# Transformer block step with adaptive norms, gated convolution, windowed attention and feed-forward

A Trainium2 kernel in Tile, and a series of changes to it. Each change is traced through the code, then its result is given.

The kernel processes 512 prompt tokens and 64 decode tokens in a feature-major layout, with 576 token columns split into the two groups of `GRP`. Most weight products are done by `kstep`, which multiplies float32r high and low parts in three matmuls per 128-row block and token group and accumulates in a two-bank `mm` tile or a one-bank `aux` tile. `split` makes the parts with a ScalarE copy and a VectorE subtraction, and most activations and parts live in the 54 slots of tag `a`. Attention and the later modulation run as generators that `tick` advances between the steps of `product`. Tile derives semaphores from tile accesses, and up to the line `pinned[0] = PIN` the TensorE wrappers also keep their calls in program order.

## The inputs

The reference program's inputs, by name, type and shape:

~~~text
x_prompt: float32 [1, 512, 1024]
x_sample: float32 [8, 8, 1024]
c_prompt: float32 [1, 1024]
c_sample: float32 [8, 1024]
state_conv: float32 [1, 8, 2, 1024]
cache_k_win: float32 [1, 8, 128, 4, 64]
cache_v_win: float32 [1, 8, 128, 4, 64]
state_ffn_conv: float32 [1, 8, 2, 2816]
norm1_g: float32 [1, 1024]
norm2_g: float32 [1, 1024]
w_ada: float32 [1, 1024, 6144]
b_ada: float32 [1, 6144]
w_in: float32 [1, 1024, 6656]
conv_w: float32 [1, 3, 1024]
w_conv_out: float32 [1, 1024, 1024]
attn_sinks: float32 [1, 16]
w_attn_out: float32 [1, 1024, 1024]
w_mix_out: float32 [1, 1024, 1024]
w_up: float32 [1, 1024, 5632]
ffn_conv_w: float32 [1, 3, 2816]
w_down: float32 [1, 2816, 1024]
final_g: float32 [1024]
~~~

## The kernel

This version passes the check below.

~~~python
from contextlib import ExitStack
import numpy as np
import concourse.bass as bass
import concourse.tile as tile
from concourse import mybir
from concourse._compat import with_exitstack
from concourse.masks import make_identity
F32 = mybir.dt.float32
F32R = mybir.dt.float32r
AF = mybir.ActivationFunctionType
ALU = mybir.AluOpType
AX = mybir.AxisListType
P = 128
D = 1024
NK = D // P
SEQ = 512
NB = 8
NT = SEQ + 64
GRP = [(0, 256), (256, 576)]
NKV = 4
HD = 64
FF = 2816
NF = FF // P
FCH = [(0, 8), (8, 16), (16, 22)]
LATE = 4
EPS = 1e-6
NEG = -1e33
A_BUFS = 54
W_BUFS = 4
PIN = False
CND, CNS, CIND, CSL, CEND = 0, 256, 768, 772, 776
def shape_constants():
    c = np.zeros((P, CEND), np.float32)
    i = np.arange(P)[:, None]
    j = np.arange(2 * P)[None, :]
    dist = P + i - j
    c[:, CND : CND + 2 * P] = np.where((dist >= 0) & (dist <= P), -dist, NEG)
    row = np.arange(P)
    b, t = row // 32, row % 8
    g = 2 * (row % 16 // 8) + row % 32 // 16
    d = P + t[:, None] - np.arange(P)[None, :]
    col = np.arange(P) - 64
    kb, kt = col // 8, col % 8
    for q in range(2):
        at = CNS + q * 2 * P
        c[:, at : at + P] = np.where(d <= P, -d, NEG)
        ok = (col >= 0)[None, :] & (kb[None, :] == 4 * q + b[:, None])
        ok = ok & (kt[None, :] <= t[:, None])
        c[:, at + P : at + 2 * P] = np.where(ok, kt[None, :] - t[:, None], NEG)
    c[row, CIND + g] = 1.0
    for h in range(NKV):
        c[:, CSL + h] = 2.0 ** (-8.0 * (4 * h + g + 1) / 16)
    return c
@with_exitstack
def step_kernel(ctx: ExitStack, tc: tile.TileContext, ins: dict, outs: list):
    nc = tc.nc
    PSUM = bass.MemoryType.PSUM
    (y_p, y_s, ncv_p, nk_p, nv_p, nff_p, ncv_s, nk_s, nv_s, nff_s) = outs
    cp = ctx.enter_context(tc.tile_pool(name="cp", bufs=1))
    ap_ = ctx.enter_context(tc.tile_pool(name="ap", bufs=A_BUFS))
    wp = ctx.enter_context(tc.tile_pool(name="wp", bufs=3))
    sp = ctx.enter_context(tc.tile_pool(name="sp", bufs=2))
    dp = ctx.enter_context(tc.tile_pool(name="dp", bufs=1, space=bass.MemoryType.DRAM))
    cnt = [0]
    pm = ctx.enter_context(tc.tile_pool(name="pm", bufs=2, space=PSUM))
    pa = ctx.enter_context(tc.tile_pool(name="pa", bufs=4, space=PSUM))
    def nm(s):
        cnt[0] += 1
        return f"{s}{cnt[0]}"
    def slot(s, dt=F32, shape=None):
        return ap_.tile(shape or [P, NT], dt, tag="a", name=nm(s))
    def mmps():
        return pm.tile([P, 1024], F32, tag="mm", name=nm("mm"))
    def aux():
        return pa.tile([P, 512], F32, tag="aux", name=nm("aux"))
    pinned = [True]
    def matmul(*args, **kwargs):
        done = nc.tensor.matmul(*args, **kwargs)
        return tc.keep_in_program_order(done) if pinned[0] else done
    def transpose(*args):
        done = nc.tensor.transpose(*args)
        return tc.keep_in_program_order(done) if pinned[0] else done
    def pf(ps):
        return ps[:, 256:832]
    def pv(t):
        return t[:, 0:512]
    def sv(t):
        return t[:, 512:576]
    def b8(t):
        return t.rearrange("p (b t) -> p b t", b=8)
    def bc(a):
        return a.unsqueeze(2).to_broadcast([P, 8, 8])
    def split(hi, lo, src):
        first = nc.scalar.activation(hi, src, AF.Copy)
        nc.vector.tensor_tensor(out=lo, in0=src, in1=hi.bitcast(F32), op=ALU.subtract)
        return first.ins
    def split_slot(src, s):
        hi, lo = slot(s + "h", F32R), slot(s + "l", F32R)
        split(hi, lo, src)
        return hi, lo
    def load_w(src, nk):
        raw = wp.tile([P, nk, P], F32, tag="raw", name=nm("raw"), bufs=W_BUFS)
        nc.sync.dma_start(raw, src)
        return raw
    def split_w(raw):
        nk = raw.shape[1]
        hi = wp.tile([P, nk, P], F32R, tag="whi", name=nm("whi"), bufs=W_BUFS)
        lo = wp.tile([P, nk, P], F32R, tag="wlo", name=nm("wlo"), bufs=W_BUFS)
        split(hi, lo, raw)
        return (lambda k: hi[:, k, :]), (lambda k: lo[:, k, :])
    def split_w_slots(raw):
        nk = raw.shape[1]
        parts = []
        for k0 in range(0, nk, 4):
            n = min(4, nk - k0)
            hi, lo = slot("wh", F32R, [P, n, P]), slot("wl", F32R, [P, n, P])
            split(hi, lo, raw[:, k0 : k0 + n, :])
            parts.append((hi, lo))
        return (lambda k: parts[k // 4][0][:, k % 4, :]), (lambda k: parts[k // 4][1][:, k % 4, :])
    def weights(src, nk):
        return split_w(load_w(src, nk))
    filler = []
    def fill(gen, rate):
        filler[:] = [gen, rate, 0.0]
    def tick():
        if filler:
            filler[2] += filler[1]
            while filler and filler[2] >= 1.0:
                filler[2] -= 1.0
                if next(filler[0], True):
                    filler.clear()
    def drain():
        while filler:
            if next(filler[0], True):
                filler.clear()
    def kstep(dst, w, xs, k, groups=(0, 1)):
        hi, lo = w
        xh, xl = xs[k]
        first, last = k == 0, k == len(xs) - 1
        for wt, x, st, sp_ in ((hi(k), xh, first, False), (hi(k), xl, False, False), (lo(k), xh, False, last)):
            for g in groups:
                matmul(dst[g], wt, x[:, GRP[g][0] : GRP[g][1]], start=st, stop=sp_)
    def halves(ps):
        return ps[:, 256:512], ps[:, 512:832]
    def product(w, xs):
        ps = mmps()
        for k in range(len(xs)):
            kstep(halves(ps), w, xs, k)
            tick()
        return pf(ps)
    def product_g(w, xs, g, bank=None):
        a = aux() if bank is None else bank
        dst = a[:, : GRP[g][1] - GRP[g][0]]
        for k in range(len(xs)):
            kstep({g: dst}, w, xs, k, (g,))
        return dst
    def kpm(w, m0, k0=0, nk=NK):
        return w[k0 * P : (k0 + nk) * P, m0 : m0 + P].rearrange("(k p) m -> p k m", p=P)
    w_in = ins["w_in"][0]
    csb = [slot("c", shape=[P, 512]) for _ in range(2)]
    for hh in range(2):
        c = slice(hh * 512, hh * 512 + 512)
        nc.vector.memset(csb[hh][:32], 0.0)
        nc.sync.dma_start(csb[hh][0:1, :], ins["c_prompt"][:, c])
        nc.sync.dma_start(csb[hh][1:9, :], ins["c_sample"][:, c])
    par = cp.tile([88, P], F32, tag="par", name="par")
    nc.gpsimd.dma_start(par[0:48, :], ins["b_ada"].rearrange("o (r c) -> (o r) c", c=P))
    nc.gpsimd.dma_start(par[48:56, :], ins["norm1_g"].rearrange("o (r c) -> (o r) c", c=P))
    nc.gpsimd.dma_start(par[56:64, :], ins["norm2_g"].rearrange("o (r c) -> (o r) c", c=P))
    nc.gpsimd.dma_start(par[64:88, :], ins["conv_w"].rearrange("o a (r c) -> (o a r) c", c=P))
    xs_tok = []
    for i in range(5):
        hv = []
        for hh in range(2):
            t = slot("x", shape=[P, 512])
            cs = slice(hh * 512, hh * 512 + 512)
            if i < 4:
                nc.sync.dma_start(t, ins["x_prompt"][0, i * P : (i + 1) * P, cs])
            else:
                nc.sync.dma_start(t[:64], ins["x_sample"].flatten_outer_dims()[:, cs])
            hv.append(t)
        xs_tok.append(hv)
    def load(dst, src):
        return tc.keep_in_program_order(nc.sync.dma_start(dst, src))
    def ada1_load(c):
        w = []
        for k2 in range(4):
            pair = []
            for base in (D, 0):
                t = slot("ad", shape=[P, 2, 256])
                at = base + 256 * c
                load(
                    t,
                    ins["w_ada"][0, k2 * 256 : k2 * 256 + 256, at : at + 256].rearrange(
                        "(k p) m -> p k m", p=P
                    ),
                )
                pair.append(t)
            w.append(pair)
        return w
    aw = [ada1_load(0)]
    wk = [wp.tile([P, NK, P], F32, tag="raw", name=nm("raw"), bufs=W_BUFS) for _ in range(2)]
    for j in range(2):
        last_load = load(wk[j], kpm(w_in, 4096 + j * P))
    for c in range(1, 4):
        aw.append(ada1_load(c))
    ident = cp.tile([P, P], F32, tag="ident", name="ident")
    make_identity(nc, ident)
    ones = cp.tile([P, P], F32, tag="ones", name="ones")
    nc.gpsimd.memset(ones, 1.0)
    mhalf = cp.tile([P, 8], F32, tag="mhalf", name="mhalf")
    nc.gpsimd.memset(mhalf, -0.5)
    csg = [slot("c", shape=[P, 512]) for _ in range(2)]
    for hh in range(2):
        silu = nc.scalar.activation(csg[hh][:32], csb[hh][:32], AF.Silu)
    cT = cp.tile([P, NK, 32], F32, tag="cT", name="cT")
    a = aux()
    for k in range(NK):
        c = (k % 4) * P
        transpose(
            a[:, k * 32 : k * 32 + 32], csg[k // 4][:32, c : c + P], ident[:32, :32]
        )
    nc.vector.tensor_copy(out=cT.rearrange("p k r -> p (k r)"), in_=a[:, :256])
    parT = cp.tile([P, 88], F32, tag="parT", name="parT")
    a = aux()
    transpose(a[:, :88], par, ident[:88, :88])
    nc.vector.tensor_copy(out=parT, in_=a[:, :88])
    modT = cp.tile([P, 48, 9], F32, tag="modT", name="modT")
    rs = cp.tile([P, 8], F32, tag="rs", name="rs")
    nc.gpsimd.memset(rs, 1.0)
    part = cp.tile([P, 2, 8], F32, tag="part1", name="part1")
    nc.gpsimd.memset(part, 0.0)
    xTt = [wp.tile([P, 4, NT], F32, tag="oh", name=nm("xT"), bufs=2) for _ in range(2)]
    xT = [xTt[k // 4][:, k % 4, :] for k in range(NK)]
    with tc.issue_after(silu.ins):
        junk = slot("junk", shape=[P, 512])
        for i in range(5):
            n = P if i < 4 else 64
            for hh in range(2):
                square = nc.scalar.activation(
                    junk[:n], xs_tok[i][hh][:n], AF.Square, accum_out=part[:n, hh, i : i + 1]
                )
    for i in range(5):
        n = P if i < 4 else 64
        for hh in range(2):
            a = aux()
            for c in range(4):
                transpose(
                    a[:, c * P : c * P + n], xs_tok[i][hh][:n, c * P : c * P + P], ident[:n, :n]
                )
            nc.vector.tensor_copy(
                out=xTt[hh][:, :, i * P : i * P + n],
                in_=a.rearrange("p (c t) -> p c t", c=4)[:, :, :n],
            )
    def rows_rsqrt(out, src, n=P):
        nc.vector.tensor_scalar(
            out=out, in0=src, scalar1=1.0 / D, scalar2=EPS, op0=ALU.mult, op1=ALU.add
        )
        nc.gpsimd.tensor_tensor(out=out, in0=out, in1=mhalf[:n, : out.shape[1]], op=ALU.pow)
    nc.vector.tensor_tensor(out=rs, in0=part[:, 0, :], in1=part[:, 1, :], op=ALU.add)
    rows_rsqrt(rs[:, :5], rs[:, :5])
    def spread(dst, r, rows):
        matmul(
            dst, r.to_broadcast([P, P]), ident[:, rows[0] : rows[1]], start=True, stop=True
        )
    def spread_group(r, g, rows=(64, P)):
        a = aux()
        for i in (0, 1) if g == 0 else (2, 3, 4):
            at = i * P - GRP[g][0]
            if i < 4:
                spread(a[:, at : at + P], r[:, i : i + 1], (0, P))
            else:
                spread(a[:, at : at + 64], r[:, 4:5], rows)
        return a[:, : GRP[g][1] - GRP[g][0]]
    def modulate(t, c0, c1, A, b_blk, k, hi, lo):
        p1 = min(c1, 512)
        scaled = nc.vector.tensor_scalar(
            out=t[:, c0:p1], in0=t[:, c0:p1], scalar1=A[:, k, 0:1], scalar2=modT[:, b_blk + k, 0:1],
            op0=ALU.mult, op1=ALU.add,
        )
        if c1 > 512:
            s4 = b8(sv(t))
            nc.gpsimd.tensor_tensor(out=s4, in0=s4, in1=bc(A[:, k, 1:9]), op=ALU.mult)
            nc.gpsimd.tensor_tensor(out=s4, in0=s4, in1=bc(modT[:, b_blk + k, 1:9]), op=ALU.add)
        return scaled.ins, split(hi[:, c0:c1], lo[:, c0:c1], t[:, c0:c1])
    def affine(out, sc_blk, g_col, n):
        nc.vector.scalar_tensor_tensor(
            out=out,
            in0=modT[:, sc_blk : sc_blk + n, :],
            scalar=1.0,
            in1=parT[:, g_col : g_col + n].unsqueeze(2).to_broadcast([P, n, 9]),
            op0=ALU.add,
            op1=ALU.mult,
        )
    A1 = cp.tile([P, NK, 9], F32, tag="A1", name="A1")
    h = []
    kps = [mmps() for _ in range(2)]
    def normed(c):
        out = []
        for k in (2 * c, 2 * c + 1):
            t = slot("xn")
            for g, (c0, c1) in enumerate(GRP):
                nc.vector.tensor_tensor(
                    out=t[:, c0:c1], in0=R[g], in1=xT[k][:, c0:c1], op=ALU.mult
                )
            out.append(t)
        return out
    def ada1_step(c, k2):
        if k2 == 0:
            ada1_ps.append(aux())
        for k in (2 * k2, 2 * k2 + 1):
            for j in range(4):
                matmul(
                    ada1_ps[c][32 * j : 32 * j + 32, :P],
                    cT[:, k, :],
                    aw[c][k2][j // 2][:, k % 2, (j % 2) * P : (j % 2) * P + P],
                    start=(k == 0),
                    stop=(k == NK - 1),
                )
    def ada1_row(c):
        row = slot("row", shape=[P, P])
        return row, nc.scalar.copy(row, ada1_ps[c][:, :P]).ins
    ada1_ps = []
    def h_chunk(c, row, xn):
        a = aux()
        transpose(a[:, :P], row, ident)
        src = a[:, :P].rearrange("p (x c r) -> p x c r", x=2, c=2)
        for x, b0 in ((0, 8 + 2 * c), (1, 2 * c)):
            nc.vector.tensor_tensor(
                out=modT[:, b0 : b0 + 2, :],
                in0=src[:, x, :, 0:9],
                in1=parT[:, b0 : b0 + 2].unsqueeze(2).to_broadcast([P, 2, 9]),
                op=ALU.add,
            )
        affine(A1[:, 2 * c : 2 * c + 2, :], 8 + 2 * c, 48 + 2 * c, 2)
        for k in (2 * c, 2 * c + 1):
            hi, lo = slot("hh", F32R), slot("hl", F32R)
            done = modulate(xn[k - 2 * c], 0, NT, A1, 0, k, hi, lo)
            h.append((hi, lo))
        return done
    for k2 in range(4):
        ada1_step(0, k2)
    row, copied = ada1_row(0)
    R = [spread_group(rs, g, (0, 64)) for g in range(2)]
    h_scaled, h_ready = h_chunk(0, row, normed(0))
    with tc.issue_after(copied), tc.issue_after(h_scaled):
        wk = [split_w(w) for w in wk]
    for k2 in range(4):
        ada1_step(1, k2)
    for c in range(4):
        if c < 3:
            row, _ = ada1_row(c + 1)
            xn = normed(c + 1)
        hk = h + [None] * (NK - len(h))
        for x in range(4):
            kstep(halves(kps[x % 2]), wk[x % 2], hk, 2 * c + x // 2)
            if x == 0 and c < 3:
                _, h_ready = h_chunk(c + 1, row, xn)
            if c < 2:
                ada1_step(c + 2, x)
    pinned[0] = PIN
    xT_dram = dp.tile([2, P, 4, NT], F32, name="xT_dram")
    for x in range(2):
        for y in range(2):
            c = slice(2 * y, 2 * y + 2)
            tc.keep_in_program_order(nc.gpsimd.dma_start(xT_dram[x, :, c], xTt[x][:, c]))
    kT = []
    for j in range(2):
        t = slot("kT")
        nc.scalar.copy(t, pf(kps[j]))
        kT.append(t)
    wv = []
    with tc.issue_after(last_load.ins):
        raws = []
        for kk in range(2):
            raw = wp.tile([P, 4, 256], F32, tag="raw", name=nm("raw"), bufs=W_BUFS)
            load(raw, w_in[kk * 512 : kk * 512 + 512, 4352:4608].rearrange("(k p) m -> p k m", p=P))
            raws.append(raw)
    for raw in raws:
        hi = wp.tile([P, 4, 256], F32R, tag="whi", name=nm("whi"), bufs=W_BUFS)
        lo = wp.tile([P, 4, 256], F32R, tag="wlo", name=nm("wlo"), bufs=W_BUFS)
        with tc.issue_after(h_ready):
            split(hi, lo, raw)
        wv.append((hi, lo))
    V = [slot("V", shape=[P, 2, 256]) for _ in range(3)]
    def vt(i):
        return V[i // 2][:, i % 2, :]
    def tok_cols(t, i):
        at = i * P if i < 4 else NT - P
        return t[:, at : at + P]
    for i in range(5):
        ps = aux()
        for k in range(NK):
            whi, wlo = (x[:, k % 4, :] for x in wv[k // 4])
            hh, hl = (tok_cols(x, i) for x in h[k])
            matmul(ps[:, :256], hh, whi, start=(k == 0), stop=False)
            matmul(ps[:, :256], hh, wlo, start=False, stop=False)
            matmul(ps[:, :256], hl, whi, start=False, stop=(k == NK - 1))
        nc.scalar.copy(vt(i), ps[:, :256])
    nvs = nv_s[0].rearrange("b w h d -> b w (h d)")
    nks = nk_s[0].rearrange("b w h d -> b w (h d)")
    nc.gpsimd.dma_start(nv_p[0, 0].rearrange("w h d -> w (h d)"), vt(3))
    nc.gpsimd.dma_start(nvs[:, 120:128, :], vt(4)[64:128, :])
    for i in (3, 4):
        a = aux()
        for j in range(2):
            transpose(a[:, j * P : j * P + P], tok_cols(kT[j], i), ident)
        t = slot("kout", shape=[P, 256])
        nc.scalar.copy(t, a[:, :256])
        if i == 3:
            nc.gpsimd.dma_start(nk_p[0, 0].rearrange("w h d -> w (h d)"), t)
        else:
            nc.gpsimd.dma_start(nks[:, 120:128, :], t[64:128, :])
    HALF = (slice(0, 64), slice(64, 128))
    KS, QS = {}, {}
    qS = slot("qS", shape=[P, 2, 2, 4, 2, 2, 8])
    qX = slot("qX", shape=[P, 2, 2, 4, 2, 8])
    def key_parts(hd):
        mine, other = HALF[hd % 2], HALF[1 - hd % 2]
        kh, kl = slot("kh", F32R, [P, 512]), slot("kl", F32R, [P, 512])
        split(kh[mine], kl[mine], pv(kT[hd // 2])[mine])
        for x in (kh, kl):
            nc.sync.dma_start(x[other].bitcast(F32), x[mine].bitcast(F32))
        KS[hd] = kh, kl
    def queries(t):
        ps = product(weights(kpm(w_in, 3072 + t * P), NK), h)
        low = slot("low", F32R, [P, 512])
        hd, g2 = t // 2, t % 2
        qq = [slot("q", F32R, [P, 512]) for _ in range(2)]
        for par in range(2):
            nc.scalar.activation(qq[par][HALF[par]], pv(ps)[HALF[par]], AF.Copy, scale=HD**-0.5)
        for par in range(2):
            q, mine, other = qq[par], HALF[par], HALF[1 - par]
            nc.vector.scalar_tensor_tensor(
                out=low[mine], in0=pv(ps)[mine], scalar=HD**-0.5, in1=q[mine].bitcast(F32),
                op0=ALU.mult, op1=ALU.subtract,
            )
            nc.sync.dma_start(q[other].bitcast(F32), low[mine].bitcast(F32))
            QS[4 * hd + 2 * g2 + par] = q
            dst = qS[:, hd // 2, :, :, par, g2, :] if par == hd % 2 else qX[:, hd // 2, :, :, g2, :]
            nc.vector.tensor_scalar(
                out=dst[mine], in0=sv(ps)[mine].rearrange("p (q b t) -> p q b t", q=2, b=4),
                scalar1=HD**-0.5, scalar2=None, op0=ALU.mult,
            )
        if g2 == 1:
            par = 1 - hd % 2
            for q in range(2):
                nc.sync.dma_start(
                    qS[HALF[1 - par], hd // 2, q, :, par, :, :].rearrange("p b g t -> p b (g t)"),
                    qX[HALF[par], hd // 2, q].rearrange("p b g t -> p b (g t)"),
                )
    key_parts(0)
    for t in range(2):
        queries(t)
    con = slot("con", shape=[P, 520])
    nc.sync.dma_start(con[:, 0:256], ins["consts"][:, CND : CND + 256])
    nd = con[:, 0:256]
    con2 = slot("con2", shape=[P, 520])
    nc.sync.dma_start(con2, ins["consts"][:, CNS:CEND])
    nds = con2[:, 0:512].rearrange("p (q c) -> p q c", q=2)
    ind = con2[:, 512:516]
    slo = con2[:, 516:520]
    snk = cp.tile([P, 16], F32, tag="snk", name="snk")
    nc.sync.dma_start(snk, ins["attn_sinks"][0, :].partition_broadcast(P))
    nsnk = cp.tile([P, 16], F32, tag="nsnk", name="nsnk")
    nc.vector.tensor_scalar(out=nsnk, in0=snk, scalar1=-1.0, scalar2=None, op0=ALU.mult)
    snks = cp.tile([P, 4], F32, tag="snks", name="snks")
    sel = cp.tile([P, 4, 4], F32, tag="sel", name="sel")
    nc.vector.tensor_tensor(
        out=sel,
        in0=snk.rearrange("p (h g) -> p h g", h=4),
        in1=ind.unsqueeze(1).to_broadcast([P, 4, 4]),
        op=ALU.mult,
    )
    nc.vector.reduce_sum(out=snks, in_=sel, axis=AX.X)
    nsnks = cp.tile([P, 4], F32, tag="nsnks", name="nsnks")
    nc.vector.tensor_scalar(out=nsnks, in0=snks, scalar1=-1.0, scalar2=None, op0=ALU.mult)
    par2 = cp.tile([66, P], F32, tag="par2", name="par2")
    nc.sync.dma_start(par2, ins["ffn_conv_w"].rearrange("o a (r c) -> (o a r) c", c=P))
    par2T = cp.tile([P, 66], F32, tag="par2T", name="par2T")
    a = aux()
    transpose(a[:, :66], par2, ident[:66, :66])
    nc.scalar.copy(par2T, a[:, :66])
    def state_in(src, nm_, n):
        t = cp.tile([P, n, 16], F32, tag=nm_, name=nm_)
        ps = aux()
        for m0 in range(0, n, 4):
            c = min(4, n - m0)
            s = slot("st", shape=[P, 512])
            nc.sync.dma_start(
                s[:16, : c * P], src.rearrange("o b r c -> (o b r) c")[:, m0 * P : (m0 + c) * P]
            )
            for m in range(c):
                at = (m0 + m) * 16
                transpose(ps[:, at : at + 16], s[:16, m * P : m * P + P], ident[:16, :16])
        nc.scalar.copy(t.rearrange("p m r -> p (m r)"), ps[:, : n * 16])
        return t
    stT = state_in(ins["state_conv"], "stT", NK)
    ot = [wp.tile([P, 4, NT], F32, tag="oh", name=nm("o"), bufs=2) for _ in range(2)]
    def softmax(s, n, sinks, nsinks, w):
        nmx = sp.tile([P, n], F32, tag="nmx", name=nm("nmx"))
        for x in range(n // 2):
            nc.vector.tensor_reduce(
                out=nmx[:, 2 * x : 2 * x + 2], in_=s[x][:, :, :w], axis=AX.X, op=ALU.max, negate=True
            )
        nc.vector.tensor_tensor(out=nmx, in0=nmx, in1=nsinks, op=ALU.min)
        den = sp.tile([P, n], F32, tag="den", name=nm("den"))
        for x in range(n):
            nc.scalar.activation(
                s[x // 2][:, x % 2, :w], s[x // 2][:, x % 2, :w], AF.Exp,
                bias=nmx[:, x : x + 1], accum_out=den[:, x : x + 1],
            )
        es = sp.tile([P, n], F32, tag="es", name=nm("es"))
        nc.vector.tensor_tensor(out=es, in0=sinks, in1=nmx, op=ALU.add)
        nc.scalar.activation(es, es, AF.Exp)
        nc.vector.tensor_tensor(out=den, in0=den, in1=es, op=ALU.add)
        nc.vector.reciprocal(out=den, in_=den)
        for x in range(n):
            nc.vector.tensor_scalar(
                out=s[x // 2][:, x % 2, :w], in0=s[x // 2][:, x % 2, :w],
                scalar1=den[:, x : x + 1], scalar2=None, op0=ALU.mult,
            )
    def decode_scores(q, s, cV):
        kTc = []
        for x in (2 * q, 2 * q + 1):
            raw = slot("ck", shape=[P, 2, 256])
            nc.sync.dma_start(
                raw, ins["cache_k_win"][0, 2 * x : 2 * x + 2].rearrange("b w h d -> w b (h d)")
            )
            v = slot("cV", shape=[P, 2, 256])
            nc.sync.dma_start(
                v, ins["cache_v_win"][0, 2 * x : 2 * x + 2].rearrange("b w h d -> w b (h d)")
            )
            cV.append(v)
            a = aux()
            for b in range(2):
                for j in range(2):
                    at = (b * 2 + j) * P
                    transpose(a[:, at : at + P], raw[:, b, j * P : j * P + P], ident)
            t = slot("kTc", shape=[P, 2, 2, P])
            nc.scalar.copy(t.rearrange("p b j w -> p (b j w)"), a)
            kTc.append(t)
            yield False
        s += [slot("s", shape=[P, 2, 256]) for _ in range(2)]
        S = [aux() for _ in range(2)]
        for j in range(2):
            at = j * 256
            lhs = qS[:, j, q].rearrange("p b x g t -> p (b x g t)")
            for b in range(4):
                for hf in range(2):
                    matmul(
                        S[hf][32 * b : 32 * b + 32, at : at + P],
                        lhs[HALF[hf], 32 * b : 32 * b + 32],
                        kTc[b // 2][HALF[hf], b % 2, j, :],
                        start=True, stop=True,
                    )
            for hf in range(2):
                matmul(
                    S[hf][:, at + P : at + 2 * P], lhs[HALF[hf]], tok_cols(kT[j][HALF[hf]], 4),
                    start=True, stop=True,
                )
            for hf in range(2):
                hd = 2 * j + hf
                nc.vector.scalar_tensor_tensor(
                    out=s[j][:, hf, :], in0=nds[:, q, :], scalar=slo[:, hd : hd + 1],
                    in1=S[hf][:, at : at + 256], op0=ALU.mult, op1=ALU.add,
                )
            yield False
        softmax(s, 4, snks, nsnks, 256)
        yield False
    def decode_values(q, s, cV):
        pt = []
        for kt in range(2):
            a = aux()
            for hd in range(4):
                transpose(
                    a[:, hd * P : hd * P + P], s[hd // 2][:, hd % 2, kt * P : kt * P + P], ident
                )
            t = slot("pt", shape=[P, 512])
            nc.scalar.copy(t, a)
            pt.append(t)
            yield False
        yield False
        c = slice(512 + 32 * q, 512 + 32 * q + 32)
        for j in range(2):
            O = aux()
            matmul(O, vt(4)[:, j * P : j * P + P], pt[1], start=True, stop=False)
            p4 = pt[0].rearrange("p (h b r) -> p h b r", h=4, b=4)
            o4 = O.rearrange("p (h b r) -> p h b r", h=4, b=4)
            for b in range(4):
                matmul(
                    o4[:, :, b, :], cV[b // 2][:, b % 2, j * P : j * P + P], p4[:, :, b, :],
                    start=False, stop=(b == 3),
                )
            oX = slot("oX", shape=[P, 2, 32])
            for hf in range(2):
                src = O[HALF[hf]].rearrange("p (h b x g t) -> p h x g b t", h=4, b=4, x=2, g=2)
                src = src[:, 2 * j + hf]
                dst = ot[j][:, 2 * hf : 2 * hf + 2, c]
                nc.scalar.copy(
                    dst[HALF[hf]].rearrange("p g (b t) -> p g b t", b=4), src[:, hf]
                )
                nc.scalar.copy(
                    oX[HALF[hf]].rearrange("p g (b t) -> p g b t", b=4), src[:, 1 - hf]
                )
                nc.sync.dma_start(dst[HALF[1 - hf]], oX[HALF[hf]])
            yield False
    def prompt_scores(hd, i, ss, _):
        while 4 * hd + 3 not in QS:
            yield False
        w = 256 if i else P
        k0 = (i - 1) * P if i else 0
        ss += [slot("s", shape=[P, 2, 256]) for _ in range(2)]
        kh, kl = (x[:, k0 : k0 + 256] for x in KS[hd])
        for x in range(2):
            S = aux()
            for e in range(2):
                q = QS[4 * hd + 2 * x + e][:, i * P : i * P + P]
                dst = S[:, e * 256 : e * 256 + 256]
                matmul(dst, q, kh, start=True, stop=False)
                matmul(dst, q, kl, start=False, stop=True)
            for e in range(2):
                nc.vector.scalar_tensor_tensor(
                    out=ss[x][:, e, :w], in0=nd[:, 256 - w : 256],
                    scalar=2.0 ** (-8.0 * (4 * hd + 2 * x + e + 1) / 16),
                    in1=S[:, e * 256 : e * 256 + w], op0=ALU.mult, op1=ALU.add,
                )
            yield False
        softmax(ss, 4, snk[:, 4 * hd : 4 * hd + 4], nsnk[:, 4 * hd : 4 * hd + 4], w)
        yield False
    def prompt_values(hd, i, ss, _):
        nkt = 2 if i else 1
        pts = []
        for kt in range(nkt):
            a = aux()
            for par in range(2):
                for x in range(2):
                    at = (2 * par + x) * P
                    transpose(
                        a[:, at : at + P], ss[x][:, par, kt * P : kt * P + P], ident
                    )
            t = slot("pt", shape=[P, 512])
            nc.scalar.copy(t, a)
            pts.append(t)
            yield False
        yield False
        O = aux()
        for kt in range(nkt):
            for par in range(2):
                matmul(
                    O[HALF[par], :256],
                    vt(i - nkt + 1 + kt)[:, hd * 64 : hd * 64 + 64],
                    pts[kt][:, par * 256 : par * 256 + 256],
                    start=(kt == 0), stop=(kt == nkt - 1),
                )
            yield False
        nc.scalar.copy(
            ot[hd // 2][:, 2 * (hd % 2) : 2 * (hd % 2) + 2, i * P : i * P + P],
            O[:, :256].rearrange("p (g c) -> p g c", g=2),
        )
        yield False
    def attention():
        units = [(prompt_scores, prompt_values, (hd, i)) for hd in range(4) for i in range(4)]
        units += [(decode_scores, decode_values, (q,)) for q in range(2)]
        before = None
        for sc, va, arg in units + [(None, None, None)]:
            s, more = [], []
            if sc is not None:
                yield from sc(*arg, s, more)
            if before is not None:
                yield from before
            before = va(*arg, s, more) if va is not None else None
        yield True
    sto = cp.tile([P, NF, 18], F32, tag="sto", name="sto")
    def padded():
        t = slot("pad", shape=[P, 594])
        nc.gpsimd.memset(t[:, 0:2], 0.0)
        return t
    def b10(t):
        return t[:, 514:594].rearrange("p (b e) -> p b e", b=8)
    def conv(u, w0, w1, w2, st):
        nc.gpsimd.tensor_copy(out=b10(u)[:, :, 0:2], in_=st.rearrange("p (b e) -> p b e", b=8))
        y = slot("y", shape=[P, 594])
        nc.scalar.activation(y[:, :592], u[:, 0:592], AF.Copy, scale=w0)
        nc.vector.scalar_tensor_tensor(
            out=y[:, :592], in0=u[:, 1:593], scalar=w1, in1=y[:, :592], op0=ALU.mult, op1=ALU.add
        )
        nc.vector.scalar_tensor_tensor(
            out=y[:, :592], in0=u[:, 2:594], scalar=w2, in1=y[:, :592], op0=ALU.mult, op1=ALU.add
        )
        return y
    def conv_times(ps, y):
        t = slot("cy")
        nc.vector.tensor_tensor(out=pv(t), in0=pv(ps), in1=pv(y), op=ALU.mult)
        nc.vector.tensor_tensor(out=b8(sv(t)), in0=b8(sv(ps)), in1=b10(y)[:, :, 0:8], op=ALU.mult)
        return t
    def keep_state(u, m):
        nc.gpsimd.tensor_copy(out=sto[:, m, 0:2], in_=u[:, 512:514])
        nc.gpsimd.tensor_copy(
            out=sto[:, m, 2:18].rearrange("p (b e) -> p b e", b=8), in_=b10(u)[:, :, 8:10]
        )
    def state_out(n, dst_p, dst_s):
        for m0 in range(0, n, 4):
            c = min(4, n - m0)
            a = aux()
            for m in range(c):
                transpose(a[:18, m * P : m * P + P], sto[:, m0 + m, :], ident)
            t = slot("so", shape=[P, 512])
            nc.scalar.copy(t[:18, : c * P], a[:18, : c * P])
            cs = slice(m0 * P, (m0 + c) * P)
            nc.gpsimd.dma_start(dst_p.rearrange("o b r c -> (o b r) c")[:, cs], t[0:2, : c * P])
            nc.gpsimd.dma_start(dst_s.rearrange("o b r c -> (o b r) c")[:, cs], t[2:18, : c * P])
    fill(attention(), 0.75)
    gcv = []
    for m in range(NK):
        if m in (5, 6):
            src, dst = ((ins["cache_k_win"], nks), (ins["cache_v_win"], nvs))[m - 5]
            tc.keep_in_program_order(
                nc.gpsimd.dma_start(
                    dst[:, 0:120, :].rearrange("b (x w) c -> b x (w c)", x=2),
                    src[0].rearrange("b w h d -> b w (h d)")[:, 8:128, :].rearrange(
                        "b (x w) c -> b x (w c)", x=2
                    ),
                )
            )
        if 1 <= m <= 3:
            key_parts(m)
            for t in (2 * m, 2 * m + 1):
                queries(t)
        ps = product(weights(kpm(w_in, 1024 + m * P), NK), h)
        c_sb = slot("c")
        nc.scalar.copy(c_sb, ps)
        ps = product(weights(kpm(w_in, 2048 + m * P), NK), h)
        u = padded()
        nc.vector.tensor_tensor(out=u[:, 2:514], in0=pv(ps), in1=pv(c_sb), op=ALU.mult)
        nc.vector.tensor_tensor(
            out=b10(u)[:, :, 2:10], in0=b8(sv(ps)), in1=b8(sv(c_sb)), op=ALU.mult
        )
        keep_state(u, m)
        y = conv(u, parT[:, 64 + m : 65 + m], parT[:, 72 + m : 73 + m], parT[:, 80 + m : 81 + m], stT[:, m, :])
        ps = product(weights(kpm(w_in, m * P), NK), h)
        gcv.append(split_slot(conv_times(ps, y), "g"))
    drain()
    state_out(NK, ncv_p[:], ncv_s[:])
    def modulation(c0):
        ps = aux()
        for k in range(NK):
            for j in range(4):
                t = slot("ada", shape=[P, 512])
                c = c0 + 512 * j
                nc.sync.dma_start(t, ins["w_ada"][0, k * P : k * P + P, c : c + 512])
                matmul(
                    ps[32 * j : 32 * j + 32, :], cT[:, k, :], t, start=(k == 0), stop=(k == NK - 1)
                )
            yield False
        row = slot("row", shape=[P, 512])
        nc.scalar.copy(row, ps)
        t = aux()
        yield False
        for cc in range(4):
            transpose(t[:, cc * P : cc * P + P], row[:, cc * P : cc * P + P], ident)
        b0 = c0 // P
        nc.vector.tensor_tensor(
            out=modT[:, b0 : b0 + 16, :].rearrange("p (j c) r -> p j c r", j=4),
            in0=t.rearrange("p (c j r) -> p j c r", c=4, j=4)[:, :, :, 0:9],
            in1=parT[:, b0 : b0 + 16]
            .rearrange("p (j c) -> p j c", j=4)
            .unsqueeze(3)
            .to_broadcast([P, 4, 4, 9]),
            op=ALU.add,
        )
        yield False
    def modulations():
        yield from modulation(2048)
        yield from modulation(4096)
        yield True
    fill(modulations(), 22 / 256)
    ma = []
    for m in range(NK):
        ps = product(weights(kpm(w_in, 4608 + m * P), NK), h)
        sg = slot("sg")
        nc.scalar.activation(sg, ps, AF.Sigmoid)
        ps = product(weights(kpm(ins["w_conv_out"][0], m * P), NK), gcv)
        t = slot("ma")
        nc.vector.tensor_tensor(out=t, in0=ps, in1=sg, op=ALU.mult)
        ma.append(t)
    o = [split_slot(ot[j][:, g, :], "o") for j in range(2) for g in range(4)]
    mixed = []
    wao = ins["w_attn_out"][0]
    for m in range(NK):
        ps = product(weights(kpm(w_in, 5632 + m * P), NK), h)
        sg = slot("sg")
        nc.scalar.activation(sg, ps, AF.Sigmoid)
        ps = product(weights(kpm(wao, m * P), NK), o)
        t = slot("yb")
        nc.vector.tensor_tensor(out=t, in0=ps, in1=sg, op=ALU.mult)
        nc.vector.tensor_tensor(out=t, in0=t, in1=ma[m], op=ALU.add)
        mixed.append(split_slot(t, "mx"))
    drain()
    def residual(ps, xt, blk, c0=0, c1=NT):
        p1 = min(c1, 512)
        nc.vector.scalar_tensor_tensor(
            out=xt[:, c0:p1], in0=ps[:, : p1 - c0], scalar=modT[:, blk, 0:1], in1=xt[:, c0:p1],
            op0=ALU.mult, op1=ALU.add,
        )
        if c1 > 512:
            t = sp.tile([P, 64], F32, tag="rt", name=nm("rt"))
            nc.vector.tensor_tensor(
                out=b8(t), in0=b8(ps[:, p1 - c0 :]), in1=bc(modT[:, blk, 1:9]), op=ALU.mult
            )
            nc.vector.tensor_tensor(out=sv(xt), in0=sv(xt), in1=t, op=ALU.add)
    acc = slot("acc")
    def squares(xt, m, c0=0, c1=NT):
        if m == 0:
            nc.scalar.activation(acc[:, c0:c1], xt[:, c0:c1], AF.Square)
        else:
            sq = slot("sq")
            nc.scalar.activation(sq[:, c0:c1], xt[:, c0:c1], AF.Square)
            nc.vector.tensor_tensor(
                out=acc[:, c0:c1], in0=acc[:, c0:c1], in1=sq[:, c0:c1], op=ALU.add
            )
    stF = state_in(ins["state_ffn_conv"], "stF", NF)
    A2 = cp.tile([P, NK, 9], F32, tag="A2", name="A2")
    affine(A2, 32, 56, NK)
    x1t = [wp.tile([P, 4, NT], F32, tag="oh", name=nm("x1"), bufs=2) for _ in range(2)]
    for x in range(2):
        nc.gpsimd.dma_start(x1t[x], xT_dram[x])
    x1 = [x1t[k // 4][:, k % 4, :] for k in range(NK)]
    late = []
    for m in range(NK - 3):
        w = weights(kpm(ins["w_mix_out"][0], m * P), NK)
        if m >= NK - 6:
            late.append(split_w_slots(load_w(kpm(ins["w_mix_out"][0], (m + 3) * P), NK)))
        residual(product(w, mixed), x1[m], 16 + m)
        squares(x1[m], m)
    def mix_late(m, g):
        ps = product_g(late[m - NK + 3], mixed, g)
        residual(ps, x1[m], 16 + m, *GRP[g])
        squares(x1[m], m, *GRP[g])
    r2 = cp.tile([P, 8], F32, tag="r2", name="r2")
    def norm2_rows(g):
        a = aux()
        i0, i1 = (0, 2) if g == 0 else (2, 5)
        for i in range(i0, i1):
            matmul(a[:, 2 * i : 2 * i + 2], tok_cols(acc, i), ones[:, 0:2], start=True, stop=True)
        src = a[:, 2 * i0 : 2 * i1].rearrange("p (i e) -> p i e", e=2)[:, :, 0]
        rows_rsqrt(r2[:, i0:i1], src)
    h2 = [(slot("2h", F32R), slot("2l", F32R)) for _ in range(NK)]
    def norm2_scale(g, k):
        c0, c1 = GRP[g]
        p1 = min(c1, 512)
        t = slot("t2")
        nc.vector.scalar_tensor_tensor(
            out=t[:, c0:p1], in0=x1[k][:, c0:p1], scalar=A2[:, k, 0:1], in1=R[g][:, : p1 - c0],
            op0=ALU.mult, op1=ALU.mult,
        )
        if c1 > 512:
            s = sv(t)
            nc.gpsimd.tensor_tensor(out=b8(s), in0=b8(sv(x1[k])), in1=bc(A2[:, k, 1:9]), op=ALU.mult)
            nc.vector.tensor_tensor(out=s, in0=s, in1=R[g][:, p1 - c0 :], op=ALU.mult)
            nc.gpsimd.tensor_tensor(
                out=b8(s), in0=b8(s), in1=bc(modT[:, 24 + k, 1:9]), op=ALU.add
            )
        return t
    def norm2_parts(g, k, t):
        c0, c1 = GRP[g]
        p1 = min(c1, 512)
        hi, lo = h2[k]
        B = modT[:, 24 + k, 0:1]
        nc.scalar.activation(hi[:, c0:p1], t[:, c0:p1], AF.Identity, bias=B)
        nc.vector.scalar_tensor_tensor(
            out=lo[:, c0:p1], in0=t[:, c0:p1], scalar=B, in1=hi[:, c0:p1].bitcast(F32),
            op0=ALU.add, op1=ALU.subtract,
        )
        if c1 > 512:
            split(sv(hi), sv(lo), sv(t))
    for m in range(NK - 3, NK):
        mix_late(m, 0)
    mix_late(NK - 3, 1)
    R = {}
    norm2_rows(0)
    mix_late(NK - 2, 1)
    R[0] = spread_group(r2, 0)
    mix_late(NK - 1, 1)
    w_up, w_dn = ins["w_up"][0], ins["w_down"][0]
    def ffn_conv(ps, m):
        u = padded()
        if isinstance(ps, list):
            nc.scalar.copy(u[:, 2:258], ps[0])
            nc.scalar.copy(u[:, 258:514], ps[1][:, :256])
            last = ps[1][:, 256:320]
        else:
            nc.scalar.copy(u[:, 2:514], pv(ps))
            last = sv(ps)
        nc.scalar.copy(b10(u)[:, :, 2:10], b8(last))
        keep_state(u, m)
        y = conv(u, par2T[:, m : m + 1], par2T[:, 22 + m : 23 + m], par2T[:, 44 + m : 45 + m], stF[:, m, :])
        nc.scalar.activation(y[:, :592], y[:, :592], AF.Gelu)
        return y
    class TokenTile:
        def __init__(self, i):
            self.i = i
            self.n, self.at = (P, i * P) if i < 4 else (64, 512)
            self.ps = [aux() for _ in range(2)]
            self.part = sp.tile([P, 2], F32, tag="part", name=nm("part"), bufs=4)
            self.out = [slot("yo", shape=[P, 512]) for _ in range(2)]
        def turn(self, ks):
            for k in ks:
                transpose(
                    self.ps[k // 4][: self.n, (k % 4) * P : (k % 4) * P + P],
                    x1[k][:, self.at : self.at + self.n],
                    ident,
                )
        def square(self, hh):
            n = self.n
            nc.scalar.activation(
                self.out[hh][:n], self.ps[hh][:n], AF.Square,
                accum_out=self.part[:n, hh : hh + 1],
            )
        def first_half(self):
            n = self.n
            self.square(0)
            self.pre = slot("yg", shape=[P, 512])
            nc.vector.tensor_tensor(
                out=self.pre[:n], in0=self.ps[0][:n], in1=fg[0][:n], op=ALU.mult
            )
        def finish(self):
            n, i = self.n, self.i
            self.square(1)
            fr = sp.tile([P, 1], F32, tag="fr", name=nm("fr"), bufs=4)
            nc.vector.tensor_tensor(
                out=fr[:n], in0=self.part[:n, 0:1], in1=self.part[:n, 1:2], op=ALU.add
            )
            rows_rsqrt(fr[:n], fr[:n], n)
            nc.scalar.mul(self.out[0][:n], self.pre[:n], fr[:n])
            nc.vector.scalar_tensor_tensor(
                out=self.out[1][:n], in0=self.ps[1][:n], scalar=fr[:n], in1=fg[1][:n],
                op0=ALU.mult, op1=ALU.mult,
            )
            for hh in range(2):
                cs = slice(hh * 512, hh * 512 + 512)
                if i < 4:
                    nc.sync.dma_start(y_p[0, i * P : i * P + P, cs], self.out[hh])
                else:
                    nc.sync.dma_start(y_s.flatten_outer_dims()[:, cs], self.out[hh][:64])
    for m0, m1 in FCH:
        act = []
        for m in range(m0, m1):
            if m == 0:
                ws = [weights(kpm(w_up, c * P), NK) for c in (0, NF, 1)]
                acc2 = [mmps() for _ in range(2)]
                first = [halves(x) for x in acc2] + [None]
                pend = [(0, k) for k in range(NK)] + [(1, k) for k in range(NK)]
                ahead = [norm2_scale(0, 0), norm2_scale(0, 1)]
                for at, (g, k) in enumerate(pend):
                    norm2_parts(g, k, ahead.pop(0))
                    if at + 2 < len(pend):
                        if at + 2 == NK:
                            R[1] = spread_group(r2, 1)
                        ahead.append(norm2_scale(*pend[at + 2]))
                    if at == 0:
                        first[2] = [aux()[:, :256], aux()[:, :320]]
                    for dst, w in zip(first, ws):
                        kstep(dst, w, h2, k, (g,))
                    if at == 2:
                        norm2_rows(1)
                y = ffn_conv(pf(acc2[0]), m)
                ps = pf(acc2[1])
            elif m == 1:
                y = ffn_conv(first[2], m)
                ps = product(weights(kpm(w_up, FF + m * P), NK), h2)
            else:
                y = ffn_conv(product(weights(kpm(w_up, m * P), NK), h2), m)
                ps = product(weights(kpm(w_up, FF + m * P), NK), h2)
            act.append(split_slot(conv_times(ps, y), "f"))
        if m1 < NF:
            for m in range(NK):
                ps = product(weights(kpm(w_dn, m * P, m0, m1 - m0), m1 - m0), act)
                residual(ps, x1[m], 40 + m)
            continue
        fg = [slot("fg", shape=[P, 512]) for _ in range(2)]
        for hh in range(2):
            nc.sync.dma_start(fg[hh], ins["final_g"][hh * 512 : hh * 512 + 512].partition_broadcast(P))
        state_out(NF, nff_p[:], nff_s[:])
        late = []
        for m in range(NK):
            raw = load_w(kpm(w_dn, m * P, m0, m1 - m0), m1 - m0)
            if m < NK - LATE:
                residual(product(split_w(raw), act), x1[m], 40 + m)
            else:
                late.append(split_w_slots(raw))
        def down_late(m, g):
            ps = product_g(late[m - NK + LATE], act, g, mmps())
            residual(ps, x1[m], 40 + m, *GRP[g])
        for m in range(NK - LATE, NK):
            down_late(m, 1)
        down_late(NK - LATE, 0)
        for i in (2, 3, 4):
            tt = TokenTile(i)
            tt.turn(range(NK))
            tt.first_half()
            tt.finish()
        down_late(NK - LATE + 1, 0)
        for m in range(NK - LATE + 2, NK - 1):
            down_late(m, 0)
        tts = [TokenTile(i) for i in range(2)]
        for tt in tts:
            tt.turn(range(NK - 1))
            tt.first_half()
        down_late(NK - 1, 0)
        for tt in tts:
            tt.turn((NK - 1,))
            tt.finish()
_TC = {"schedule_with_timeline_sim": True}
_INS = [
    "x_prompt", "x_sample", "c_prompt", "c_sample", "state_conv", "cache_k_win", "cache_v_win",
    "state_ffn_conv", "norm1_g", "norm2_g", "w_ada", "b_ada", "w_in", "conv_w", "w_conv_out",
    "attn_sinks", "w_attn_out", "w_mix_out", "w_up", "ffn_conv_w", "w_down", "final_g",
]
_OUTS = [
    (1, 512, 1024), (8, 8, 1024), (1, 1, 2, 1024), (1, 1, 128, 4, 64), (1, 1, 128, 4, 64),
    (1, 1, 2, 2816), (1, 8, 2, 1024), (1, 8, 128, 4, 64), (1, 8, 128, 4, 64), (1, 8, 2, 2816),
]
def kernel(**inputs):
    import concourse.bacc as _bacc
    import concourse.tile as _tile
    from concourse.bass_utils import run_bass_kernel_spmd as _run
    nc = _bacc.Bacc("TRN2", target_bir_lowering=False, num_devices=1)
    arrays, args = {}, {}
    for name in _INS:
        arrays[f"in_{name}"] = np.ascontiguousarray(inputs[name])
    arrays["in_consts"] = shape_constants()
    for name, a in arrays.items():
        args[name[3:]] = nc.dram_tensor(name, a.shape, mybir.dt.from_np(a.dtype), kind="ExternalInput").ap()
    outs = [
        nc.dram_tensor(f"out_{i}", shape, F32, kind="ExternalOutput").ap()
        for i, shape in enumerate(_OUTS)
    ]
    with _tile.TileContext(nc, **_TC) as tc:
        step_kernel(tc, args, outs)
    r = _run(nc, [arrays], core_ids=[0])
    return tuple(r.results[0][f"out_{i}"] for i in range(len(_OUTS)))
~~~

## The check

Each version is built for the chip and then run in the instruction-level simulator with its race detector on. The run must end, and the outputs must be finite and agree with the reference within bounds. A version can fail by a data race (a PSUM bank conflict among them), a semaphore race, a deadlock, NaN or inf, wrong values, a read of memory that it has not written, or a refusal by the build. The simulator fills memory that was never written with NaN and refuses most reads of bytes that still belong to an earlier tile. Tile gives a tile its slot at its first write; tiles of one tag take their slots in the order in which the code first writes them, while other ready work may be reordered; a deadlock over slots is found when the kernel is built.

## Change 1, to the kernel above

~~~diff
--- before.py
+++ after.py
@@ -28,6 +28,7 @@
 A_BUFS = 54
 W_BUFS = 4
 PIN = False
+MOD_AHEAD = 2
 CND, CNS, CIND, CSL, CEND = 0, 256, 768, 772, 776
 def shape_constants():
     c = np.zeros((P, CEND), np.float32)
@@ -742,39 +743,71 @@
         gcv.append(split_slot(conv_times(ps, y), "g"))
     drain()
     state_out(NK, ncv_p[:], ncv_s[:])
-    def modulation(c0):
-        ps = aux()
-        for k in range(NK):
-            for j in range(4):
-                t = slot("ada", shape=[P, 512])
-                c = c0 + 512 * j
-                nc.sync.dma_start(t, ins["w_ada"][0, k * P : k * P + P, c : c + 512])
-                matmul(
-                    ps[32 * j : 32 * j + 32, :], cT[:, k, :], t, start=(k == 0), stop=(k == NK - 1)
-                )
-            yield False
-        row = slot("row", shape=[P, 512])
-        nc.scalar.copy(row, ps)
-        t = aux()
-        yield False
-        for cc in range(4):
-            transpose(t[:, cc * P : cc * P + P], row[:, cc * P : cc * P + P], ident)
-        b0 = c0 // P
-        nc.vector.tensor_tensor(
-            out=modT[:, b0 : b0 + 16, :].rearrange("p (j c) r -> p j c r", j=4),
-            in0=t.rearrange("p (c j r) -> p j c r", c=4, j=4)[:, :, :, 0:9],
-            in1=parT[:, b0 : b0 + 16]
-            .rearrange("p (j c) -> p j c", j=4)
-            .unsqueeze(3)
-            .to_broadcast([P, 4, 4, 9]),
-            op=ALU.add,
-        )
-        yield False
+    chi = cp.tile([P, NK, 32], F32R, tag="chi", name="chi")
+    clo = cp.tile([P, NK, 32], F32R, tag="clo", name="clo")
+    both = cp.tile([P, NK, 32], F32R, tag="both", name="both")
+    split(chi, clo, cT)
+    nc.vector.tensor_copy(out=both[:, :, 0:16], in_=chi[:, :, 0:16].bitcast(F32))
+    nc.vector.tensor_copy(out=both[:, :, 16:32], in_=clo[:, :, 0:16].bitcast(F32))
+    def modulation_load(c0, k):
+        out = []
+        for j in range(4):
+            t = slot("ada", shape=[P, 512])
+            c = c0 + 512 * j
+            nc.sync.dma_start(t, ins["w_ada"][0, k * P : k * P + P, c : c + 512])
+            out.append(t)
+        return out
+    def modulation_split(raw):
+        out = []
+        for t in raw:
+            hi, lo = slot("ah", F32R, [P, 512]), slot("al", F32R, [P, 512])
+            split(hi, lo, t)
+            out.append((hi, lo))
+            yield False
+        ready.append(out)
+    MOD = [(c0, k) for c0 in (2048, 4096) for k in range(NK)]
+    ready, loaded = [], [modulation_load(*MOD[x]) for x in range(MOD_AHEAD)]
     def modulations():
-        yield from modulation(2048)
-        yield from modulation(4096)
+        yield from modulation_split(loaded.pop(0))
+        for x, (c0, k) in enumerate(MOD):
+            if x + MOD_AHEAD < len(MOD):
+                loaded.append(modulation_load(*MOD[x + MOD_AHEAD]))
+            if loaded:
+                yield from modulation_split(loaded.pop(0))
+            if k == 0:
+                ps = aux()
+            now = ready.pop(0)
+            for y in range(2):
+                for j in range(4):
+                    matmul(
+                        ps[32 * j : 32 * j + 32, :], (both, chi)[y][:, k, :], now[j][y],
+                        start=(k == 0 and y == 0), stop=(k == NK - 1 and y == 1),
+                    )
+            yield False
+            if k < NK - 1:
+                continue
+            row = slot("row", shape=[P, 512])
+            nc.scalar.copy(row, ps)
+            t = aux()
+            yield False
+            for cc in range(4):
+                transpose(t[:, cc * P : cc * P + P], row[:, cc * P : cc * P + P], ident)
+            b0 = c0 // P
+            out = modT[:, b0 : b0 + 16, :].rearrange("p (j c) r -> p j c r", j=4)
+            src = t.rearrange("p (c j r) -> p j c r", c=4, j=4)
+            nc.vector.tensor_tensor(
+                out=out,
+                in0=src[:, :, :, 0:9],
+                in1=parT[:, b0 : b0 + 16]
+                .rearrange("p (j c) -> p j c", j=4)
+                .unsqueeze(3)
+                .to_broadcast([P, 4, 4, 9]),
+                op=ALU.add,
+            )
+            nc.vector.tensor_tensor(out=out, in0=out, in1=src[:, :, :, 16:25], op=ALU.add)
+            yield False
         yield True
-    fill(modulations(), 22 / 256)
+    fill(modulations(), 90 / 256)
     ma = []
     for m in range(NK):
         ps = product(weights(kpm(w_in, 4608 + m * P), NK), h)
~~~

The change computes the modulation products from float32r high and low parts of `cT` and `w_ada`, loading `MOD_AHEAD` steps ahead and adding two row groups of `ps` into `modT`. Two things are to be checked: whether the live `ada`, `ah` and `al` tiles fit in `A_BUFS` beside `h`, `gcv`, `ma` and `o`, and whether rows 0:9 and 16:25 of each quadrant together hold every required product.

`h` and `o` each hold 16 slots until the products of `m = 7` in the second loop. `tick` makes 8 × 90/256 = 2.8125 calls per product, so call 72 falls in the 26th product, the `wao` product of `m = 4`. It opens `x = 13`, which loads `MOD[15]` and splits the first tile of `MOD[14]`. Live are 16 `h`, 16 `o`, 4 `ma`, 8 `mixed`, 1 `sg` and 8 `ada`: 53, even with all of `MOD[13]` returned. `hi` takes the 54th slot and `lo` waits.

The `ada` tiles need that `lo` or later splits. `sg` and `ma[4]` need `yb`, which queues behind `lo`, so this product keeps one of two `mm` slots. The gate product of `m = 5` keeps the other, since its `sg` queues behind `lo` too. No later product starts, so `h`, `o` and `mixed` stay held.

Rows 9:32 of `chi` are zero. Rows 0:9 collect `chi` with both parts and rows 16:25 collect `clo` with `hi`, so the products are complete, but the schedule cannot be built.

Verdict: it deadlocks.

Result: the version deadlocked.

~~~text
DeadlockException: Deadlock detected!
Tile al914_5940 (needed by I-5942, InstTensorTensor from kernel.py::96) is waiting for a slot of tag 'a' of pool 'ap' (bufs=54); all of that tag's slots are held by ada885_5792, ada886_5794, ada887_5796, ada888_5798, ada909_5931, ada910_5933, ada911_5935, ada912_5937, ah913_5939, hh104_583, hh106_590, hh73_341, hh75_348, hh86_415, hh88_422, hh95_499, hh97_506, hl105_584, hl107_591, hl74_342, hl76_349, hl87_416, hl89_423, hl96_500, hl98_507, ma706_4711, ma728_4857, ma750_5011, ma774_5160, mxh813_5339, mxh838_5499, mxh862_5650, mxh892_5813, mxl814_5340, mxl839_5500, mxl863_5651, mxl893_5814, oh7 [cut]
Tile mm932_6043 (needed by I-6044, InstMatmult from kernel.py::79) is waiting for a slot of tag 'mm' of pool 'pm' (bufs=2); all of that tag's slots are held by mm908_5892, mm923_5978.
[cut]
~~~

## Change 2, to the kernel above

~~~diff
--- before.py
+++ after.py
@@ -846,9 +846,11 @@
         src = a[:, 2 * i0 : 2 * i1].rearrange("p (i e) -> p i e", e=2)[:, :, 0]
         rows_rsqrt(r2[:, i0:i1], src)
     h2 = [(slot("2h", F32R), slot("2l", F32R)) for _ in range(NK)]
-    def norm2_scale(g, k):
+    def norm2_h(g, k):
         c0, c1 = GRP[g]
         p1 = min(c1, 512)
+        hi, lo = h2[k]
+        B = modT[:, 24 + k, 0:1]
         t = slot("t2")
         nc.vector.scalar_tensor_tensor(
             out=t[:, c0:p1], in0=x1[k][:, c0:p1], scalar=A2[:, k, 0:1], in1=R[g][:, : p1 - c0],
@@ -861,12 +863,6 @@
             nc.gpsimd.tensor_tensor(
                 out=b8(s), in0=b8(s), in1=bc(modT[:, 24 + k, 1:9]), op=ALU.add
             )
-        return t
-    def norm2_parts(g, k, t):
-        c0, c1 = GRP[g]
-        p1 = min(c1, 512)
-        hi, lo = h2[k]
-        B = modT[:, 24 + k, 0:1]
         nc.scalar.activation(hi[:, c0:p1], t[:, c0:p1], AF.Identity, bias=B)
         nc.vector.scalar_tensor_tensor(
             out=lo[:, c0:p1], in0=t[:, c0:p1], scalar=B, in1=hi[:, c0:p1].bitcast(F32),
@@ -885,14 +881,8 @@
     w_up, w_dn = ins["w_up"][0], ins["w_down"][0]
     def ffn_conv(ps, m):
         u = padded()
-        if isinstance(ps, list):
-            nc.scalar.copy(u[:, 2:258], ps[0])
-            nc.scalar.copy(u[:, 258:514], ps[1][:, :256])
-            last = ps[1][:, 256:320]
-        else:
-            nc.scalar.copy(u[:, 2:514], pv(ps))
-            last = sv(ps)
-        nc.scalar.copy(b10(u)[:, :, 2:10], b8(last))
+        nc.scalar.copy(u[:, 2:514], pv(ps))
+        nc.scalar.copy(b10(u)[:, :, 2:10], b8(sv(ps)))
         keep_state(u, m)
         y = conv(u, par2T[:, m : m + 1], par2T[:, 22 + m : 23 + m], par2T[:, 44 + m : 45 + m], stF[:, m, :])
         nc.scalar.activation(y[:, :592], y[:, :592], AF.Gelu)
@@ -906,7 +896,7 @@
             self.out = [slot("yo", shape=[P, 512]) for _ in range(2)]
         def turn(self, ks):
             for k in ks:
-                transpose(
+                nc.tensor.transpose(
                     self.ps[k // 4][: self.n, (k % 4) * P : (k % 4) * P + P],
                     x1[k][:, self.at : self.at + self.n],
                     ident,
@@ -946,31 +936,23 @@
     for m0, m1 in FCH:
         act = []
         for m in range(m0, m1):
+            wa = weights(kpm(w_up, m * P), NK)
             if m == 0:
-                ws = [weights(kpm(w_up, c * P), NK) for c in (0, NF, 1)]
-                acc2 = [mmps() for _ in range(2)]
-                first = [halves(x) for x in acc2] + [None]
-                pend = [(0, k) for k in range(NK)] + [(1, k) for k in range(NK)]
-                ahead = [norm2_scale(0, 0), norm2_scale(0, 1)]
-                for at, (g, k) in enumerate(pend):
-                    norm2_parts(g, k, ahead.pop(0))
-                    if at + 2 < len(pend):
-                        if at + 2 == NK:
+                wv_ = weights(kpm(w_up, FF), NK)
+                first = [mmps() for _ in range(2)]
+                for g in range(2):
+                    for k in range(NK):
+                        norm2_h(g, k)
+                        for ps, w in zip(first, (wa, wv_)):
+                            kstep(halves(ps), w, h2, k, (g,))
+                        if g == 0 and k == 2:
+                            norm2_rows(1)
+                        if g == 0 and k == 6:
                             R[1] = spread_group(r2, 1)
-                        ahead.append(norm2_scale(*pend[at + 2]))
-                    if at == 0:
-                        first[2] = [aux()[:, :256], aux()[:, :320]]
-                    for dst, w in zip(first, ws):
-                        kstep(dst, w, h2, k, (g,))
-                    if at == 2:
-                        norm2_rows(1)
-                y = ffn_conv(pf(acc2[0]), m)
-                ps = pf(acc2[1])
-            elif m == 1:
-                y = ffn_conv(first[2], m)
-                ps = product(weights(kpm(w_up, FF + m * P), NK), h2)
+                y = ffn_conv(pf(first[0]), m)
+                ps = pf(first[1])
             else:
-                y = ffn_conv(product(weights(kpm(w_up, m * P), NK), h2), m)
+                y = ffn_conv(product(wa, h2), m)
                 ps = product(weights(kpm(w_up, FF + m * P), NK), h2)
             act.append(split_slot(conv_times(ps, y), "f"))
         if m1 < NF:
~~~

The change merges `norm2_scale` and `norm2_parts` into `norm2_h`, drops the look-ahead and the third early product, and calls `nc.tensor.transpose` directly in `turn`. Two things are to be checked: whether `R[1]` is spread from finished `r2` columns before `norm2_h(1, k)` reads it, and whether both token groups accumulate undisturbed in the `first` tiles until `ffn_conv` and `conv_times` read them.

`norm2_rows(1)` is traced at `g == 0 and k == 2`, after `mix_late(NK - 1, 1)` has traced the last addition into `acc`. It writes `r2[:, 2:5]` through `rows_rsqrt`. `spread_group(r2, 1)` at `k == 6` reads columns 2, 3 and 4, and `norm2_h(1, 0)` is traced two steps later. Each pair shares a tile (`acc`, `r2`, the `aux` tile of `R[1]`), so each read waits for its write. `R[0]` and `R[1]` hold two of the four `aux` slots, which leaves two for short-lived tiles.

`halves` puts group 0 in columns 256:512 and group 1 in 512:832 of a 1024-column tile. With 512 fp32 per bank these are different banks. The Trainium skill, page "PSUM — Partial Sum Buffer", states that a starting matmul clears bits only in its own bank, so the start of group 1 leaves group 0 alone.

The two `first` tiles fill both `mm` slots. The next `mmps()` is written by the product of `m = 1`, which waits until `ffn_conv` or `conv_times` has released one. Every remaining `ffn_conv` argument comes from `pf`, so the dropped list branch has no caller.

Verdict: it passes the check.

Result: the version passed the check.

## Change 3, to the kernel above

~~~diff
--- before.py
+++ after.py
@@ -749,7 +749,7 @@
                 t = slot("ada", shape=[P, 512])
                 c = c0 + 512 * j
                 nc.sync.dma_start(t, ins["w_ada"][0, k * P : k * P + P, c : c + 512])
-                matmul(
+                nc.tensor.matmul(
                     ps[32 * j : 32 * j + 32, :], cT[:, k, :], t, start=(k == 0), stop=(k == NK - 1)
                 )
             yield False
@@ -758,7 +758,7 @@
         t = aux()
         yield False
         for cc in range(4):
-            transpose(t[:, cc * P : cc * P + P], row[:, cc * P : cc * P + P], ident)
+            nc.tensor.transpose(t[:, cc * P : cc * P + P], row[:, cc * P : cc * P + P], ident)
         b0 = c0 // P
         nc.vector.tensor_tensor(
             out=modT[:, b0 : b0 + 16, :].rearrange("p (j c) r -> p j c r", j=4),
@@ -827,12 +827,14 @@
         nc.gpsimd.dma_start(x1t[x], xT_dram[x])
     x1 = [x1t[k // 4][:, k % 4, :] for k in range(NK)]
     late = []
-    for m in range(NK - 3):
-        w = weights(kpm(ins["w_mix_out"][0], m * P), NK)
-        if m >= NK - 6:
-            late.append(split_w_slots(load_w(kpm(ins["w_mix_out"][0], (m + 3) * P), NK)))
-        residual(product(w, mixed), x1[m], 16 + m)
-        squares(x1[m], m)
+    for m in range(NK):
+        raw = load_w(kpm(ins["w_mix_out"][0], m * P), NK)
+        if m < NK - 3:
+            ps = product(split_w(raw), mixed)
+            residual(ps, x1[m], 16 + m)
+            squares(x1[m], m)
+        else:
+            late.append(split_w_slots(raw))
     def mix_late(m, g):
         ps = product_g(late[m - NK + 3], mixed, g)
         residual(ps, x1[m], 16 + m, *GRP[g])
@@ -842,7 +844,7 @@
         a = aux()
         i0, i1 = (0, 2) if g == 0 else (2, 5)
         for i in range(i0, i1):
-            matmul(a[:, 2 * i : 2 * i + 2], tok_cols(acc, i), ones[:, 0:2], start=True, stop=True)
+            nc.tensor.matmul(a[:, 2 * i : 2 * i + 2], tok_cols(acc, i), ones[:, 0:2], start=True, stop=True)
         src = a[:, 2 * i0 : 2 * i1].rearrange("p (i e) -> p i e", e=2)[:, :, 0]
         rows_rsqrt(r2[:, i0:i1], src)
     h2 = [(slot("2h", F32R), slot("2l", F32R)) for _ in range(NK)]
~~~

The change loads and splits the last three `w_mix_out` blocks after the first five products instead of between them, and makes the `modulation` and `norm2_rows` TensorE calls directly. Two things are to be checked: whether `late[m - NK + 3]` holds block `m` in each `mix_late` call, and whether the `late` parts get slots within `A_BUFS` beside `mixed`, `acc` and `h2` without a circular wait.

The loop runs `m` from 0 to 7. For `m` below `NK - 3` = 5 the block is split and multiplied at once; for 5, 6 and 7, `late.append(split_w_slots(raw))` runs in that order on `raw` loaded with `m * P`. `mix_late` reads `late[m - NK + 3]`, so index 0 holds block 5, index 1 block 6 and index 2 block 7.

`split_w_slots` cuts eight blocks into two parts of `hi` and `lo`, four slots per `m`, 12 in all. Beside them stand 16 `mixed`, one `acc` and later 16 `h2`: 45 of 54, with nine left for `sq` and `t2`. The first writes of `late` precede those of `h2`, so `late` waits for no `h2` slot. The `h` and `o` tiles still ahead of it are released by products traced earlier. Each `raw` is returned by its split, so its four slots keep turning.

`modulation` and `norm2_rows` are traced after `pinned[0] = PIN` with `PIN = False`. There the wrapper returns `done` unchanged, so the direct calls issue the same instructions with the same edges.

Verdict: it passes the check.

Result: the version passed the check.
